# RWKV-7-style chunked recurrence with spatial gating and dense projections

A Trainium2 kernel in Tile, and a series of changes to it. Each change is traced through the code, then its result is given.

The kernel normalises 1088 tokens, projects them in 57 blocks by TensorE matmuls over 16 k-tiles of high and low operand parts, and combines a spatial gating unit with a chunked delta-rule recurrence before the output projection. `in_group` and `out_mm` issue the main matmuls and call `poll`, which steps the Python generators in `self.side` according to modelled engine clocks. For each of eight head pairs `front` builds `AR` and `KB`, and `wkv` builds `MK`, solves the triangular systems and walks 17 chunks of 64 tokens. Work buffers come from the `ufree` list, and PSUM tiles come from pools with one or two slots per tag. Flags fix the order in which dependent steps are issued, and semaphores derived from the tile accesses order them on the engines.

## The inputs

The reference program's inputs, by name, type and shape:

~~~text
x_prompt: float32 [1, 1024, 2048]
x_sample: float32 [1, 64, 2048]
state_b_wkv: float32 [1, 1, 16, 64, 64]
state_b_shift: float32 [1, 1, 1, 3200]
norm_g: float32 [1, 2048]
w_in: float32 [1, 2048, 7296]
w_out: float32 [1, 2048, 2048]
sgu_ln_g: float32 [1, 1024]
sgu_ln_b: float32 [1, 1024]
sgu_w: float32 [1, 8, 128, 128]
sgu_b: float32 [1, 8, 128]
shift_mu: float32 [1, 3200]
w0: float32 [1, 1024]
w2: float32 [1, 64, 1024]
a0: float32 [1, 1024]
a2: float32 [1, 64, 1024]
k_k: float32 [1, 1024]
k_a: float32 [1, 1024]
r_k: float32 [1, 16, 64]
gn_g: float32 [1, 1024]
gn_b: float32 [1, 1024]
final_g: float32 [2048]
~~~

## The kernel

This version passes the check below. Parts that the changes do not touch are left out, as marked.

~~~python
from collections import deque
import concourse.bass as bass
import concourse.tile as tile
from concourse import mybir
F32 = mybir.dt.float32
F16 = mybir.dt.float16
BF16 = mybir.dt.bfloat16
I32 = mybir.dt.int32
AF = mybir.ActivationFunctionType
ALU = mybir.AluOpType
AX = mybir.AxisListType
PSUM = bass.MemoryType.PSUM
DRAM = bass.MemoryType.DRAM
NP, NS = 1024, 64
NT = NP + NS
D = 2048
KT = 16
NB = 57
NPAIR = 8
NCH = 17
KAPPA = 0.6065306597126334
NORM_EPS = 1e-6
LN_EPS = 1e-5
GN_EPS = 64e-5
UW = 1112
NU = 11
MG = ((0, 364), (364, 364), (728, 360))
TG = ((0, 512), (512, 512), (1024, 64))
PASSES = ((0, 0), (0, 1), (1, 0))
V_MU, V_W0, V_A0, V_KK, V_KA, V_RK, V_GG, V_GB, V_SH, V_NG = 0, 25, 33, 41, 49, 57, 65, 73, 81, 106
NV = 122
HALF = ((0, 1, 2, 3, 4, 5, 6, 8), (7, 9, 10, 11, 12, 13, 14, 15))
MIXPOS = {m: (half, j) for half in range(2) for j, m in enumerate(HALF[half])}
HEADS = ((0, 0, 0), (64, 17, 15))
PE, DV, AC, PO, DM = range(5)
def next_stage(gen):
    for w in gen:
        if w == "stage":
            return
        yield w
class Builder:
    def __init__(self, tc, sb, ps_main, ps_big, ps_sm, ps_y, dram, a):
# ... lines 43 to 47 left out
        t = lambda shape, dt, name: sb.tile(shape, dt, name=name)
# ... lines 49 to 105 left out
        self.f_d = dram.tile([8, 128, NT], F32, name="f_d")
        self.mix_d = dram.tile([16, 128, NT], F32, name="mix_d")
# ... lines 108 to 115 left out
    def now(self):
        return self.clk[PE]
    def fin(self, eng, cost, dep=None):
        t = max(self.clk[eng], self.clk[PE] if dep is None else dep) + cost
        self.clk[eng] = t
        return t + 200
    def alloc(self):
        return self.ufree.popleft()
    def galloc(self, reserve=0):
        while len(self.ufree) <= reserve:
            yield
        return self.ufree.popleft()
    def free(self, *ids):
        self.ufree.extend(ids)
    def U(self, i, w=NT):
        return self.u[i][:, 0:w]
    def add(self, gen, front=False):
        if front:
            self.side.insert(0, [0, gen])
        else:
            self.side.append([0, gen])
    def poll(self):
        self.npoll += 1
        assert self.npoll < 60000, [(g.__name__, g.gi_frame.f_lineno) for _, g in self.side]
        for it in list(self.side):
            if it[0] > self.now:
                continue
            try:
                w = next(it[1])
                it[0] = self.now + 400 if w is None else w
            except StopIteration:
                self.side.remove(it)
    def spin(self):
        self.clk[PE] += 300
        self.poll()
    def wait(self, *flags):
        while any(f not in self.flags for f in flags):
            yield
    @staticmethod
    def width(ap):
        n = 1
        for s in ap.shape[1:]:
            n *= s
        return n
    def act(self, out, in_, func, scale=1.0, bias=0.0, accum=None, dep=None):
        kw = {} if accum is None else {"accum_out": accum}
        self.nc.scalar.activation(out, in_, func, bias=bias, scale=scale, **kw)
        cost = 230 + self.width(out) / 1.2
        if func not in (AF.Copy, AF.Square, AF.Identity) and func != self.func:
            self.func = func
            cost += 1300
        return self.fin(AC, cost, dep)
    def stt(self, out, in0, s, in1, op0, op1, dep=None):
        self.nc.vector.scalar_tensor_tensor(out, in0, s, in1, op0, op1)
        return self.fin(DV, 120 + self.width(out) / 0.96, dep)
    def tt(self, out, a, b, op, eng=None, dep=None):
        (eng or self.nc.vector).tensor_tensor(out, a, b, op)
        if eng is not None:
            return self.fin(PO, 100 + self.width(out) * 2.2, dep)
        return self.fin(DV, 70 + self.width(out) / 0.96, dep)
    def ts(self, out, a, s1, s2, op0, op1=None, eng=None, dep=None):
        e = eng or self.nc.vector
        if s2 is None:
            e.tensor_scalar(out, a, s1, None, op0)
        else:
            e.tensor_scalar(out, a, s1, s2, op0, op1)
        if eng is not None:
            return self.fin(PO, 150 + self.width(out) * 5, dep)
        return self.fin(DV, 100 + self.width(out) / 1.5, dep)
    def copy(self, out, a, dep=None):
        self.nc.vector.tensor_copy(out, a)
        return self.fin(DV, 70 + self.width(out) / 0.96, dep)
    def vtr(self, out, a, dep=None):
        self.nc.vector.transpose(out, a)
        return self.fin(DV, 70 + self.width(out) / 0.96, dep)
    def recip(self, out, a, dep=None):
        self.nc.vector.reciprocal(out, a)
        return self.fin(DV, 70 + self.width(out) * 6.3, dep)
    def mm(self, out, lhsT, rhs, start=True, stop=True):
        n = self.width(out)
        k, m = lhsT.shape[0], lhsT.shape[1]
        if lhsT.dtype == F32:
            c = 42 if k <= 32 else n * 4 / 2.4 + 5
            if 32 < k and m <= 64:
                c *= 0.73
        else:
            c = max(n / 2.4 + 3.3, 28)
        self.clk[PE] += c
        self.nc.tensor.matmul(out, lhsT, rhs, start=start, stop=stop)
    def tr(self, out, in_, n=128):
        self.clk[PE] += 112
        self.nc.tensor.transpose(out, in_, self.ident[0:n, 0:n])
    def dma(self, q, out, in_, size=1 << 20):
        q.dma_start(out, in_)
        self.clk[DM] = max(self.clk[DM], self.now) + size / 330.0
        return self.clk[DM] + 2500
    def bigt(self):
        return self.ps_big.tile([128, 512], F32, tag="big", name="bigp")
    def smt(self):
        return self.ps_sm.tile([128, 512], F32, tag="sm", name="smp")
    def vcol(self, base, i):
        return self.vec[:, base + i:base + i + 1]
    def ss_col(self, m):
        half, j = MIXPOS[m]
        return self.ssm[:, half, j:j + 1]
    def pow2(self, src, si, lo, hi):
        V = self.nc.vector
        V.tensor_single_scalar(si[:, 0:1], src.bitcast(I32), 24, ALU.logical_shift_right)
        V.tensor_scalar(si[:, 1:2], si[:, 0:1], -1, hi, ALU.mult, ALU.add)
        V.tensor_scalar(si[:, 2:3], si[:, 0:1], lo, None, ALU.add)
        V.tensor_single_scalar(si[:, 1:3], si[:, 1:3], 23, ALU.logical_shift_left)
        self.fin(DV, 400)
        return si[:, 1:2].bitcast(F32), si[:, 2:3].bitcast(F32)
    def total(self, cols, ones):
        pt = self.smt()
        n = cols.shape[1]
        for j in range(n):
            self.mm(pt[:, 0:1], ones, cols[:, j:j + 1], start=(j == 0), stop=(j == n - 1))
        return pt[:, 0:1]
    def load_consts(self):
        nc, a = self.nc, self.a
        nc.sync.dma_start(self.vec[:], a["vec"])
        nc.gpsimd.dma_start(self.ident[:], a["ident"])
        for i, e in enumerate((NORM_EPS, LN_EPS, GN_EPS)):
            nc.vector.memset(self.eps[:, i:i + 1], e)
        nc.vector.memset(self.ones16[:], 1.0)
        self.act(self.xs[:, 0, 0:1], self.eps[:, 0:1], AF.Sqrt)
    def load_consts2(self):
        nc, a = self.nc, self.a
        q = nc.gpsimd
        q.dma_start(self.mask[:], a["mask"])
        q.dma_start(self.bones[:], a["bones"])
        nc.gpsimd.memset(self.scm[:], 1.0)
        nc.gpsimd.memset(self.scm[:, 0:NT:64], 0.0)
        V = nc.vector
        V.tensor_scalar(self.omu[:], self.vec[:, V_MU:V_MU + 25], -1.0, 1.0, ALU.mult, ALU.add)
        V.tensor_scalar(self.nkk[:], self.vec[:, V_KK:V_KK + 8], -1.0, None, ALU.mult)
        V.tensor_scalar(self.oka[:], self.vec[:, V_KA:V_KA + 8], -1.0, 1.0, ALU.mult, ALU.add)
        V.tensor_tensor(self.mst[:], self.vec[:, V_MU:V_MU + 25], self.vec[:, V_SH:V_SH + 25], ALU.mult)
    def gscale(self):
        f, s16 = self.pwf[:, 0], self.pw16[:, 0]
        self.act(f[:, 2:8].bitcast(BF16)[:, 0:12], self.vec[:, V_NG:V_NG + 12], AF.Square, accum=f[:, 0:1])
        self.act(f[:, 2:8].bitcast(BF16)[:, 0:4], self.vec[:, V_NG + 12:V_NG + 16], AF.Square, accum=f[:, 1:2])
        self.nc.vector.tensor_copy(s16[:, 0:2], f[:, 0:2])
        p = self.total(s16[:, 0:2], self.ones16[:])
        self.sg, self.inv_h = self.pow2(p, self.pwi[:, 0], 56, 198)
    def x_load(self, i):
        n = 128 if i < 8 else 64
        self.xarr[i] = self.dma(self.nc.sync, self.xw[i % 4][0:n], self.a["x"][i * 128:i * 128 + n, :])
    def x_stat(self, i):
        n = 128 if i < 8 else 64
        while i not in self.xarr:
            yield
        yield self.xarr[i]
        x = self.xw[i % 4][0:n]
        xs = self.xs[0:n, i, :]
        if i == 0:
            for j in range(2):
                self.act(self.junk[:, 0:1024], x[:, j * 1024:(j + 1) * 1024], AF.Square, accum=xs[:, j:j + 1])
            self.gscale()
            self.tt(xs[:, 0:1], xs[:, 0:1], xs[:, 1:2], ALU.add)
        else:
            yield self.act(self.junk[0:n], x, AF.Square, accum=xs[:, 0:1]) - 400
        f = self.act(xs[:, 1:2], xs[:, 0:1], AF.Sqrt, scale=1.0 / D, bias=self.eps[0:n, 0:1])
        self.nc.vector.reciprocal(xs[:, 2:3], xs[:, 1:2])
        self.ts(xs[:, 3:4], xs[:, 2:3], self.sg[0:n], None, ALU.mult, dep=f)
    def x_scale(self, i, j):
        n = 128 if i < 8 else 64
        x = self.xw[i % 4][0:n, j * 1024:(j + 1) * 1024]
        self.xf[i, j] = self.stt(x, x, self.xs[0:n, i, 3:4], self.u[self.gb[j]][0:n, 0:1024], ALU.mult, ALU.mult)
        return
        yield
    def x_split(self, i, b):
        n = 128 if i < 8 else 64
        yield self.xf[i, b // 2]
        x = self.xw[i % 4][0:n]
        pt = self.bigt() if b % 2 else self.smt()
        for r in range(4):
            kt = b * 4 + r
            self.tr(pt[:, r * 128:r * 128 + n], x[:, kt * 128:kt * 128 + 128], n)
        pv = pt[:].rearrange("p (r t) -> p r t", r=4)[:, :, 0:n]
        hi = self.h[0][:, b * 4:b * 4 + 4, i * 128:i * 128 + n]
        lo = self.h[1][:, b * 4:b * 4 + 4, i * 128:i * 128 + n]
        f = self.act(hi, pv, AF.Copy)
        f = self.tt(lo, pv, hi, ALU.subtract, dep=f)
        if b == 3:
            self.flags.add(("x", i))
# ... lines 303 to 305 left out
    def startup(self, jobs):
        W = [self.wprep(jobs[i], i, jobs[3] if i == 0 else None) for i in range(3)]
        S, C, T = self.x_stat, self.x_scale, self.x_split
# ... lines 309 to 331 left out
    def after_x(self):
        yield from self.wait(("x", 8))
        self.free(*self.gb)
        while len(self.ufree) < 7:
            yield
        self.sgu_load()
    def raw_load(self, job, slots=None):
        src = self.a["w_in"][job[1]] if job[0] == "in" else self.a["w_out"][job[1], job[2]]
        if slots is None:
            t = self.dma(self.nc.sync, self.raw[:], src)
            h = [self.raw[:, j * 1024:(j + 1) * 1024] for j in range(2)]
        else:
            h = [self.u[i][:, 0:1024] for i in slots]
            for j in range(2):
                t = self.dma(self.nc.sync, h[j], src[:, j * 1024:(j + 1) * 1024], 1 << 19)
        self.raws[job] = (t, h, slots)
    def wset(self, idx):
        return idx if idx < 3 else {71: 2, 72: 0}.get(idx, (idx - 3) % 2)
    def wprep(self, job, idx, nxt):
# ... lines 351 to 370 left out
        if idx < 3:
            yield "stage"
        yield self.clk[DV] + 200
        for j in range(4):
            c = slice(j * 512, (j + 1) * 512)
            r = raw[j // 2][:, j % 2 * 512:j % 2 * 512 + 512]
            f = self.act(w[0][:, c], r, AF.Copy, scale=s)
            f2 = self.stt(w[1][:, c], r, s, w[0][:, c], ALU.mult, ALU.subtract, dep=f)
            yield f
        yield f2
        if slots is not None:
            self.free(*slots)
        if nxt is not None:
            self.raw_load(nxt)
        self.flags.add(("w", job))
    def in_group(self, blk, st, t0, n):
        if t0 == 0 and not 24 <= blk < 49:
            while not self.ufree:
                self.spin()
            self.gelu_buf[blk] = self.alloc()
        if t0 == 0 and 24 <= blk < 49:
            self.zb[blk] = self.zslot[self.zi % 2]
            self.zi += 1
            self.nc.gpsimd.memset(self.zb[blk][:, 0:1], 0.0)
        ps = self.ps_main.tile([128, 512], F32, tag="m", name="mp")
        w = self.wb[st]
        i = 0
        per = 2 if n > 256 else 3
        for kt in range(KT):
            for pw, ph in PASSES:
                self.mm(ps[:, 0:n], w[pw][:, kt * 128:(kt + 1) * 128], self.h[ph][:, kt, t0:t0 + n],
                        start=(i == 0), stop=(i == 47))
                i += 1
                if n > 64 and i % per == 0:
                    self.poll()
        inv = self.sc[st][:, 2:3]
        if 24 <= blk < 49:
            o, func = self.zb[blk][:, 1 + t0:1 + t0 + n], AF.Copy
        else:
            o, func = self.U(self.gelu_buf[blk])[:, t0:t0 + n], AF.Gelu if blk < 16 else AF.Silu
            if blk in self.late:
                func = AF.Copy
        self.evt = self.act(o, ps[:, 0:n], func, scale=inv)
    def z_mix(self, blk, out):
        nc = self.nc
        z = self.zb.pop(blk)
        i = blk - 24
        nc.gpsimd.tensor_copy(self.sh[:, 0, i:i + 1], z[:, 1024:1025])
        nc.gpsimd.tensor_copy(self.sh[:, 1, i:i + 1], z[:, 1088:1089])
        om = self.omu[:, i:i + 1]
        yield self.ts(out, z[:, 1:1 + NT], om, None, ALU.mult)
        f = self.stt(out, z[:, 0:NT], self.vcol(V_MU, i), out, ALU.mult, ALU.add)
        self.stt(out[:, NP:NP + 1], z[:, 1 + NP:2 + NP], om, self.mst[:, i:i + 1], ALU.mult, ALU.add)
        yield f + 150
    def block_done(self, blk):
        if 8 <= blk < 16:
            self.add(self.v_tok(blk, self.evt))
        elif blk < 8:
            pass
        elif blk < 24:
            self.add(self.a_out(blk - 16, self.evt))
        elif blk == 48:
            self.add(self.lora_in(self.evt))
        elif blk < 48:
            self.flags.add(("z", blk))
        else:
            self.flags.add(("gb", blk - 49))
    def v_tok(self, blk, t):
        s = self.gelu_buf.pop(blk)
        g = self.U(s)
        yield t
        if blk in self.late:
            for c in (slice(0, 512), slice(512, NT)):
                yield self.act(g[:, c], g[:, c], AF.Gelu) - 300
        for i0, ni in ((0, 4), (4, 4), (8, 1)):
            pt = self.bigt()
            n = 128 if i0 < 8 else 64
            for r in range(ni):
                self.tr(pt[0:n, r * 128:(r + 1) * 128], g[:, (i0 + r) * 128:(i0 + r) * 128 + n])
            dst = self.gv[0:n, i0:i0 + ni, (blk - 8) * 128:(blk - 7) * 128]
            src = pt[0:n, 0:ni * 128].rearrange("p (r f) -> p r f", r=ni)
            if i0 == 4:
                yield self.copy(dst, src)
            else:
                yield self.act(dst, src, AF.Copy)
        self.free(s)
        if blk == 15:
            self.add(self.sgu())
    def sgu_load(self):
        nc, a = self.nc, self.a
        self.lng, self.lnb, self.sgb, self.wt, *self.fo = (self.alloc() for _ in range(6))
        for s, nm in ((self.lng, "sgu_ln_g"), (self.lnb, "sgu_ln_b"), (self.sgb, "sgu_b")):
            self.dma(nc.sync, self.u[s][:, 0:1024], a[nm].partition_broadcast(128), 1 << 19)
        wt = self.u[self.wt][:, 0:1024]
        self.dma(nc.sync, wt, a["sgu_wt"], 1 << 19)
        wv = wt.rearrange("p (h i) -> p h i", h=8)
        nc.gpsimd.affine_select(wv, wv, [[0, 8], [1, 128]], ALU.is_ge, 0.0, base=0, channel_multiplier=-1)
        self.add(self.lora_scale())
    def sgu(self):
        nc = self.nc
        nc.gpsimd.memset(self.lnm[64:128, 8, :], 1.0)
        rows = lambda i: 128 if i < 8 else 64
        for i in range(9):
            n = rows(i)
            for j in range(2):
                nc.vector.bn_stats(self.lns[0:n, j], self.gv[0:n, i, j * 512:(j + 1) * 512])
            nc.vector.bn_aggr(self.lnm[0:n, i, 0:2], self.lns[0:n])
            yield self.fin(DV, 1350)
        f = self.act(self.lnm[:, :, 2:3], self.lnm[:, :, 1:2], AF.Sqrt, bias=self.eps[:, 1:2])
        yield self.recip(self.lnm[:, :, 3:4], self.lnm[:, :, 2:3], dep=f)
        for i in range(9):
            n = rows(i)
            g = self.gv[0:n, i, :]
            m = self.lnm[0:n, i, :]
            yield self.stt(g, g, m[:, 0:1], self.u[self.lng][0:n, 0:1024], ALU.subtract, ALU.mult)
            f = self.stt(g, g, m[:, 3:4], self.u[self.lnb][0:n, 0:1024], ALU.mult, ALU.add)
            yield f
        nc.gpsimd.dma_start(self.a["o_sgu"], self.gv[0:64, 8, :])
        wt, sgb = self.u[self.wt], self.u[self.sgb]
        for h in range(8):
            fo = self.U(self.fo[h % 2])
            for c0, m in ((0, 4), (4, 4), (8, 1)):
                pt = self.bigt()
                n = 128 if c0 < 8 else 64
                for r in range(m):
                    self.mm(pt[:, r * n:(r + 1) * n], self.gv[0:n, c0 + r, h * 128:(h + 1) * 128],
                            wt[0:n, h * 128:h * 128 + n])
                b = sgb[:, h * 128:h * 128 + n].unsqueeze(1).to_broadcast([128, m, n])
                f = self.tt(fo[:, c0 * 128:c0 * 128 + m * n].rearrange("p (r i) -> p r i", r=m),
                            pt[:, 0:m * n].rearrange("p (r i) -> p r i", r=m), b, ALU.add)
                yield f - 300
            nc.gpsimd.dma_start(self.f_d[h], fo)
        self.free(self.lng, self.lnb, self.sgb, self.wt, *self.fo)
        self.flags.add("f")
    def a_load(self, i):
        yield from self.wait("f")
        s = yield from self.galloc(1)
        self.fbuf[i] = s
        self.dma(self.nc.sync, self.U(s), self.f_d[i], 1 << 19)
    def a_out(self, i, t):
# ... lines 511 to 514 left out
        gu, sg, f = self.gelu_buf.pop(i), self.gelu_buf.pop(16 + i), self.fbuf.pop(i)
        yield self.tt(self.U(gu), self.U(gu), self.U(f), ALU.mult, eng=nc.gpsimd)
        yield self.tt(self.U(gu), self.U(gu), self.U(sg), ALU.mult)
        e = self.act(self.U(sg), self.U(gu), AF.Square, accum=self.ss_col(i))
        nc.scalar.dma_start(self.mix_d[i], self.U(gu))
        yield e
        self.free(gu, sg, f)
        self.flags.add(("mix", i))
    def lora_scale(self):
        nc = self.nc
        s = yield from self.galloc()
        L = self.u[s][:, 0:1024]
        for j in range(2):
            f = self.dma(nc.sync, L, self.a["lora"][j], 1 << 19)
            yield f
            yield self.act(self.junk[:, 0:1024], L, AF.Square, accum=self.pwf[:, 1 + j, 0:1])
        self.free(s)
        yield self.copy(self.pw16[:, 1:3, 0:1], self.pwf[:, 1:3, 0:1])
        self.lws = []
# ... lines 534 to 539 left out
    def lora_in(self, t):
# ... lines 541 to 547 left out
        yield self.act(self.U(j)[64:128], z[64:128], AF.Square, accum=self.pwf[64:128, 3, 0:1])
        self.free(j)
        yield self.copy(self.pw16[64:128, 3, 0:1], self.pwf[64:128, 3, 0:1])
        p = self.total(self.pw16[64:128, 3, 0:1], self.ones16[64:128, :])
        yield self.now + 200
# ... lines 553 to 558 left out
        for c in (slice(0, 544), slice(544, NT)):
            f = self.act(hw[0:64, 0, c], z[0:64, c], AF.Copy, scale=16384.0)
            yield self.stt(hw[64:128, 0, c], z[0:64, c], 16384.0, hw[0:64, 0, c], ALU.mult, ALU.subtract, dep=f)
            f = self.act(hw[64:128, 1, c], z[64:128, c], AF.Copy, scale=sa[64:128])
            yield self.stt(hw[0:64, 1, c], z[64:128, c], sa[64:128], hw[64:128, 1, c], ALU.mult, ALU.subtract, dep=f)
        self.free(s)
        self.flags.add("hw")
    def lora(self, half, out, bias):
        for t0, n in TG:
            pt = self.bigt()
            for p in range(2):
                self.mm(pt[:, 0:n], self.lwh[:, half, p, :], self.hw[:, half, t0:t0 + n], start=(p == 0), stop=(p == 1))
            f = self.act(out[:, t0:t0 + n], pt[:, 0:n], AF.Sigmoid, bias=bias, scale=self.linv[half])
            yield f - 500
        yield f
    def front(self, q):
        nc = self.nc
        P = self.pr[q]
        lw = self.lw
        nc.gpsimd.dma_start(self.st0[q % 2][:], self.a["state"][:, q, :])
        for j in range(2):
            f = self.dma(nc.gpsimd, lw[:, j], self.a["lora"][j, :, q * 128:(q + 1) * 128], 1 << 16)
        yield from self.wait("hw")
        yield f + 1000
        for j in range(2):
            f = self.act(self.lwh[:, j, 0], lw[:, j], AF.Copy, scale=self.lws[j][0])
            f = self.stt(self.lwh[:, j, 1], lw[:, j], self.lws[j][0], self.lwh[:, j, 0], ALU.mult, ALU.subtract, dep=f)
        yield f
        c = yield from self.galloc()
        C = self.U(c)
        yield from self.lora(0, C, self.vcol(V_W0, q))
        nc.vector.tensor_tensor_scan(C, self.scm[:], C, 0.0, ALU.mult, ALU.add)
        yield self.fin(DV, 2400)
        p = yield from self.galloc()
        PX = self.u[p][:, 0:NCH * 65].rearrange("p (c t) -> p c t", t=65)
        nc.gpsimd.memset(PX[:, :, 0:1], 1.0)
        v3 = lambda x: x.rearrange("p (c t) -> p c t", t=64)
        Pinv = v3(C)
        yield self.act(PX[:, :, 1:65], Pinv, AF.Exp, scale=-KAPPA)
        yield self.act(C, C, AF.Exp, scale=KAPPA)
        nc.gpsimd.tensor_copy(self.pc[q % 2][:].unsqueeze(2), PX[:, :, 64:65])
        ai = yield from self.galloc()
        aa = self.U(ai)
        yield from self.lora(1, aa, self.vcol(V_A0, q))
        yield from self.wait(("z", 32 + q))
        k = yield from self.galloc()
        K = self.U(k)
        yield from self.z_mix(32 + q, K)
        sq = yield from self.galloc()
        SQ = self.U(sq)
        yield self.act(SQ, K, AF.Square, scale=self.vcol(V_KK, q))
        for t0, n in TG:
            pt = self.bigt()
            self.mm(pt[:, 0:n], self.bones[:], SQ[:, t0:t0 + n])
            f = self.act(SQ[:, t0:t0 + n], pt[:, 0:n], AF.Ln)
            yield f - 300
        yield self.act(SQ, SQ, AF.Exp, scale=-0.5, dep=f)
        yield self.stt(SQ, SQ, 1e12, K, ALU.min, ALU.mult)
        t = yield from self.galloc()
        T = self.U(t)
        yield self.tt(T, SQ, aa, ALU.mult, eng=nc.gpsimd)
        yield self.ts(aa, aa, self.vcol(V_KA, q), self.oka[:, q:q + 1], ALU.mult, ALU.add)
        yield self.tt(K, K, aa, ALU.mult, eng=nc.gpsimd)
        self.free(ai)
        yield from self.wait(("z", 40 + q))
        v = yield from self.galloc()
        V = self.U(v)
        yield from self.z_mix(40 + q, V)
        P["v"] = v
        yield from self.wait(("z", 24 + q))
        r = yield from self.galloc()
        R = self.U(r)
        yield from self.z_mix(24 + q, R)
        yield from self.wait("f")
        if q > 0:
            yield from self.wait(("chain", q - 1))
        self.flags.add(("vt0", q))
        self.add(self.wkv(q), front=True)
        yield self.stt(self.AR[:, :, 0, :], v3(SQ), self.vcol(V_KK, q), PX[:, :, 0:64], ALU.mult, ALU.mult)
        self.free(sq)
        yield self.tt(self.AR[:, :, 1, :], v3(R), PX[:, :, 1:65], ALU.mult)
        self.free(p)
        nk = self.nkk[:, q:q + 1]
        for h in range(2):
            hp = slice(h * 64, h * 64 + 64)
            yield self.stt(self.KB[hp, :, 1 - h, :], v3(T)[hp], nk[hp], Pinv[hp], ALU.mult, ALU.mult)
            f = self.tt(self.KB[hp, :, h, :], v3(K)[hp], Pinv[hp], ALU.mult)
            yield f
        self.free(t, c)
        self.flags.add(("ark", q))
        self.ts(self.rkb[:], self.bones[:], self.vcol(V_RK, q), None, ALU.mult)
        yield self.tt(R, R, K, ALU.mult, eng=nc.gpsimd)
        self.free(k)
        yield from self.wait(("vt", q))
        for t0, n in TG:
            pt = self.bigt()
            self.mm(pt[:, 0:n], self.rkb[:], R[:, t0:t0 + n])
            f = self.tt(V[:, t0:t0 + n], pt[:, 0:n], V[:, t0:t0 + n], ALU.mult)
            yield f - 300
        self.free(r)
        self.flags.add(("bonus", q))
    def wkv(self, q):
        nc = self.nc
        P = self.pr[q]
        AR, KB, MK, KBt, VS = self.AR, self.KB, self.MK, self.KBt, self.VS
        v3 = self.U(P["v"]).rearrange("p (c t) -> p c t", t=64)
        for h in range(2):
            for i in range(2):
                for j in range(2):
                    p, o = h * 64 + i * 32, h * 64 + j * 32
                    yield self.vtr(VS[p:p + 32, :, o:o + 32], v3[o:o + 32, :, i * 32:i * 32 + 32])
        self.flags.add(("vt", q))
        yield from self.wait(("ark", q))
        for c in range(0, NCH, 4):
            m = min(4, NCH - c)
            for h in range(2):
                hp = slice(h * 64, h * 64 + 64)
                pt = self.bigt()
                for r in range(m):
                    self.mm(pt[:, r * 128:(r + 1) * 128], KB[hp, c + r].rearrange("p s t -> p (s t)"),
                            AR[hp, c + r].rearrange("p s t -> p (s t)"))
                e = (17, 0)[h] + c
                f = self.tt(MK[:, e:e + m, :], pt[:, 0:m * 128].rearrange("p (e c) -> p e c", c=128),
                            self.mask[:].unsqueeze(1).to_broadcast([128, m, 128]), ALU.mult)
                yield f - 400
        kf = KB.rearrange("p c s t -> p c (s t)")
        if q < 7:
            for i in range(0, 128, 32):
                for j in range(0, 128, 32):
                    yield self.vtr(KBt[i:i + 32, :, j:j + 32], kf[j:j + 32, :, i:i + 32])
        else:
            for c in range(0, NCH, 4):
                pt = self.bigt()
                m = min(4, NCH - c)
                for r in range(m):
                    self.tr(pt[:, r * 128:(r + 1) * 128], kf[:, c + r, :])
                f = self.act(KBt[:, c:c + m, :], pt[:, 0:m * 128].rearrange("p (c f) -> p c f", f=128), AF.Copy)
                yield f - 300
        self.flags.add(("kbfree", q))
        xi = yield from self.galloc()
        pi = yield from self.galloc()
        qi = yield from self.galloc()
        self.flags.add(("xal", q))
        X = self.u[xi][:, 0:1024].rearrange("p (t s) -> p t s", t=32)
        PR = self.u[pi][:, 0:1024]
        Q1 = self.u[qi][:, 0:1024].rearrange("p (e s) -> p e s", s=32)
        ent = lambda ap: ap.rearrange("p e t -> p t e")
        for p0, e0, c0 in ((0, 0, 0), (32, 0, 32), (64, 2, 0), (96, 2, 32)):
            yield self.vtr(X[p0:p0 + 32], ent(MK[p0:p0 + 32, e0:e0 + 32, c0:c0 + 32]))
        for i in range(1, 31):
            n = 31 - i
            pv = PR[:, 0:n * i].rearrange("p (a b) -> p a b", b=i)
            self.tt(pv, X[:, i + 1:32, i:i + 1].to_broadcast([128, n, i]),
                    X[:, i:i + 1, 0:i].to_broadcast([128, n, i]), ALU.mult)
            f = self.tt(X[:, i + 1:32, 0:i], X[:, i + 1:32, 0:i], pv, ALU.add)
            yield f
        nc.vector.memset(self.u[xi][:, 0:1024:33], 1.0)
        yield self.vtr(ent(Q1), X.rearrange("p t s -> p s t"))
        PT = PR.rearrange("p (e t) -> p e t", t=32)
        f = self.vtr(ent(PT), X)
        yield f
        for p0, e0, l0 in HEADS:
            self.act(MK[p0:p0 + 32, e0:e0 + NCH, 0:32], PT[p0:p0 + 32, l0:l0 + NCH, :], AF.Copy)
            f = self.copy(MK[p0 + 32:p0 + 64, e0:e0 + NCH, 32:64], PT[p0 + 32:p0 + 64, l0:l0 + NCH, :])
        yield max(f, self.clk[AC] + 200)
        for c0, m in ((0, 16), (16, 1)):
            pt = self.bigt()
            for c in range(c0, c0 + m):
                for p0, e0, l0 in HEADS:
                    self.mm(pt[p0 + 32:p0 + 64, (c - c0) * 32:(c - c0) * 32 + 32], MK[p0:p0 + 32, e0 + c, 32:64],
                            Q1[p0:p0 + 32, l0 + c, :])
            for p0, e0, l0 in HEADS:
                z = slice(p0 + 32, p0 + 64)
                f = self.act(PT[z, c0:c0 + m, :], pt[z, 0:m * 32].rearrange("p (e s) -> p e s", s=32), AF.Copy)
        yield f
        for c0, m in ((0, 16), (16, 1)):
            pt = self.bigt()
            for c in range(c0, c0 + m):
                for p0, e0, l0 in HEADS:
                    z = slice(p0 + 32, p0 + 64)
                    self.mm(pt[p0:p0 + 32, (c - c0) * 32:(c - c0) * 32 + 32], PT[z, c, :], MK[z, e0 + c, 32:64])
            for p0, e0, l0 in HEADS:
                f = self.act(MK[p0:p0 + 32, e0 + c0:e0 + c0 + m, 32:64],
                             pt[p0:p0 + 32, 0:m * 32].rearrange("p (e s) -> p e s", s=32), AF.Copy)
        yield f
        self.free(xi, pi, qi)
        self.flags.add(("xfr", q))
        pc = self.pc[q % 2]
        S = None
        yn = yield from self.galloc()
        P["yn"] = yn
        for c in [16] + list(range(16)):
            Sc = self.st0[q % 2][:] if c == 16 else S
            hs = [(slice(h * 64, h * 64 + 64), slice(64 - h * 64, 128 - h * 64), (17, 0)[h] + c) for h in range(2)]
            pa = self.smt()
            for hp, br, e in hs:
                self.mm(pa[br, 0:64], MK[hp, e, 0:64], VS[hp, c, hp], start=True, stop=Sc is None)
            if Sc is not None:
                for hp, br, e in hs:
                    self.mm(pa[br, 0:64], AR[hp, c, 0, :], Sc[hp, :], start=False, stop=True)
            sar = self.sar[c % 2]
            f = self.copy(sar[:], pa[:, 0:64])
            if Sc is not None:
                self.ts(self.t1[c % 2][:], Sc, pc[:, c:c + 1], None, ALU.mult, eng=nc.gpsimd)
            yield f
            pb = self.smt()
            for hp, br, e in hs:
                self.mm(pb[br, 0:64], MK[br, e, 0:64], sar[br, :])
            f = self.act(VS[64:128, c, 0:64], pb[64:128, 0:64], AF.Copy)
            f2 = self.copy(VS[0:64, c, 64:128], pb[0:64, 0:64])
            yield max(f, f2)
            pu = self.smt()
            for h in range(2):
# ... lines 772 to 778 left out
            if c in (16, 0):
                yb = [self.ps_y.tile([128, 512], F32, tag=f"y{h}", name=f"yps{h}") for h in range(2)]
# ... lines 781 to 795 left out
            else:
                S = Sn[:]
# ... lines 798 to 819 left out
    def gn_sample(self, q):
        s = yield from self.galloc()
        y = self.yns[:].rearrange("p (i h f) -> p i h f", i=1, h=2)
        yield from self.gn_stat([y[:, :, h, :] for h in range(2)], y,
                                self.u[s][0:64, 0:128].rearrange("p (i h f) -> p i h f", i=1, h=2), self.gss, 64, 1)
        self.free(s)
        self.flags.add(("yns", q))
    def post(self, q):
        nc = self.nc
        P = self.pr[q]
# ... lines 830 to 833 left out
        YN, SQ = v4(self.u[P["yn"]][:]), v4(self.u[s][:])
# ... lines 835 to 856 left out
    def galloc7(self, staging=False):
        F = self.flags
# ... lines 859 to 871 left out
    def mix_prep(self, half, slots):
# ... lines 873 to 884 left out
        for j in range(8):
# ... lines 886 to 900 left out
            R = self.U(stg)
# ... lines 902 to 908 left out
    def mix_stage(self, half):
        for j in range(8):
            while len(self.mstg) >= 2:
                yield
            stg = yield from (self.galloc7(j < 3) if half == 0 else self.galloc())
            self.mstg[half, j] = (stg, self.dma(self.nc.gpsimd, self.U(stg), self.mix_d[HALF[half][j]], 1 << 19))
    def out_mm(self, half, ps, c, t, w, kts, start=True, stop=True):
        mt = self.mixT[half]
        i = 0
        for kt in kts:
            while kt not in mt:
                self.spin()
            for pm, pw in PASSES:
                self.mm(ps[:, c * 256:(c + 1) * 256], mt[kt][pm][:, t * 128:(t + 1) * 128],
                        w[pw][:, kt * 256:(kt + 1) * 256], start=start and i == 0, stop=stop and kt == 7 and pm == 1)
                i += 1
                if i % 4 == 0:
                    self.poll()
    def acc_view(self, g):
        return self.big[:, g * 2048:(g + 1) * 2048].rearrange("p (t n) -> p t n", n=256)
    def out_scale(self, half, st):
        inv = self.sc[st][:, 4:5]
        self.ts(inv, self.sci[st][:, 2:3].bitcast(F32), self.minv[half], None, ALU.mult)
    def out_add(self, g, st, t, nt, ps):
        a = self.acc_view(g)[:, t:t + nt, :]
        while ("acc", g) not in self.flags:
            self.spin()
        return self.stt(a, ps[:, 0:nt * 256].rearrange("p (t n) -> p t n", n=256), self.sc[st][:, 4:5], a,
                        ALU.mult, ALU.add)
    def out_first(self, st):
        w = self.wb[st]
        for t0 in (0, 4):
            ps = [self.ps_main.tile([128, 512], F32, tag="m", name="mp") for _ in range(2)]
# ... lines 942 to 952 left out
    def out_part(self, half, g, st, t, nt):
        ps = self.ps_main.tile([128, 512], F32, tag="m", name="mp")
        for r in range(nt):
            self.out_mm(half, ps, r, t + r, self.wb[st], range(8))
        return self.out_add(g, st, t, nt, ps)
    def out_group(self, half, g, st):
        self.out_scale(half, st)
        for t in range(0, 8, 2):
            if t == 6:
                self.out_sample(g, self.wb[st], self.mixT[half], self.sc[st][:, 4:5])
            f = self.out_part(half, g, st, t, 2)
            if half == 1:
                self.add(self.final(t, 2, g, f))
# ... lines 966 to 978 left out
    def out_sample(self, g, w, mt, inv):
        ps = self.ps_main.tile([128, 512], F32, tag="m", name="mp")
        for j in range(2):
            i = 0
            for kt in range(8):
                for pw, pm in PASSES:
                    self.mm(ps[:, j * 64:(j + 1) * 64], w[pw][:, kt * 256 + j * 128:kt * 256 + j * 128 + 128],
                            mt[kt][pm][:, NP:NT], start=(i == 0), stop=(i == 23))
                    i += 1
        a = self.accs[:, 2 * g:2 * g + 2, :]
        self.stt(a, ps[:, 0:128].rearrange("p (j t) -> p j t", t=64), inv, a, ALU.mult, ALU.add)
    def acc_load(self):
        nc = self.nc
        self.accs = self.big[:, 16384:17408].rearrange("p (j t) -> p j t", t=64)
        yield from self.wait(("mixT", 0))
        for g in range(8):
            self.dma(nc.gpsimd, self.acc_view(g), self.a["x"][0:NP, g * 256:(g + 1) * 256].rearrange("(t p) n -> p t n", p=128))
            if g == 0:
                nc.gpsimd.dma_start(self.accs, self.a["xts"])
            self.flags.add(("acc", g))
            yield self.now + 10000
    def fg_load(self):
# ... lines 1001 to 1003 left out
        W = self.u[self.fs[1]]
# ... lines 1005 to 1040 left out
    def final_s(self):
# ... lines 1042 to 1045 left out
        SQ = self.u[s][:, 0:1024].rearrange("p (j t) -> p j t", t=64)
        W = self.u[w]
# ... lines 1048 to 1142 left out
def kernel_body(tc, args):
    from contextlib import ExitStack
    with ExitStack() as ctx:
        p = lambda name, bufs, **kw: ctx.enter_context(tc.tile_pool(name=name, bufs=bufs, **kw))
        sb = p("sb", 1)
        pm = p("pm", 2, space=PSUM)
        pb = p("pb", 2, space=PSUM)
        psm = p("psm", 2, space=PSUM)
        psy = p("psy", 1, space=PSUM)
        dram = p("dr", 1, space=DRAM)
        with tc.manual_schedule():
            Builder(tc, sb, pm, pb, psm, psy, dram, args).run()
_OUT = {"o_y": (NP, D), "o_ys": (128, 16, 64), "o_sgu": (64, 1024), "o_sp": (8, 128, 64), "o_ss": (8, 128, 64),
# ... lines 1156 to 1184 left out
def kernel(**inputs):
# ... lines 1186 to 1190 left out
    args = {n: nc.dram_tensor(n, v.shape, mybir.dt.from_np(v.dtype), kind="ExternalInput").ap()
            for n, v in arrays.items()}
    for n, shape in _OUT.items():
        args[n] = nc.dram_tensor(n, shape, F32, kind="ExternalOutput").ap()
# ... lines 1195 to 1204 left out
~~~

## The check

Each version is built for the chip and then run in the instruction-level simulator with its race detector on. The run must end, and the outputs must be finite and agree with the reference within bounds. A version can fail by a data race (a PSUM bank conflict among them), a semaphore race, a deadlock, NaN or inf, wrong values, a read of memory that it has not written, or a refusal by the build. The simulator fills memory that was never written with NaN and refuses most reads of bytes that still belong to an earlier tile. Tile gives a tile its slot at its first write; tiles of one tag take their slots in the order in which the code first writes them, while other ready work may be reordered; a deadlock over slots is found when the kernel is built.

## Change 1, to the kernel above

~~~diff
--- before.py
+++ after.py
@@ -187,7 +187,7 @@
         return self.fin(DV, 70 + self.width(out) / 0.96, dep)
     def vtr(self, out, a, dep=None):
         self.nc.vector.transpose(out, a)
-        return self.fin(DV, 70 + self.width(out) / 0.96, dep)
+        return self.fin(DV, 1140, dep)
     def recip(self, out, a, dep=None):
         self.nc.vector.reciprocal(out, a)
         return self.fin(DV, 70 + self.width(out) * 6.3, dep)
@@ -616,9 +616,9 @@
         yield self.stt(SQ, SQ, 1e12, K, ALU.min, ALU.mult)
         t = yield from self.galloc()
         T = self.U(t)
-        yield self.tt(T, SQ, aa, ALU.mult, eng=nc.gpsimd)
+        yield self.tt(T, SQ, aa, ALU.mult)
         yield self.ts(aa, aa, self.vcol(V_KA, q), self.oka[:, q:q + 1], ALU.mult, ALU.add)
-        yield self.tt(K, K, aa, ALU.mult, eng=nc.gpsimd)
+        yield self.tt(K, K, aa, ALU.mult)
         self.free(ai)
         yield from self.wait(("z", 40 + q))
         v = yield from self.galloc()
@@ -647,7 +647,7 @@
         self.free(t, c)
         self.flags.add(("ark", q))
         self.ts(self.rkb[:], self.bones[:], self.vcol(V_RK, q), None, ALU.mult)
-        yield self.tt(R, R, K, ALU.mult, eng=nc.gpsimd)
+        yield self.tt(R, R, K, ALU.mult)
         self.free(k)
         yield from self.wait(("vt", q))
         for t0, n in TG:
@@ -661,12 +661,20 @@
         nc = self.nc
         P = self.pr[q]
         AR, KB, MK, KBt, VS = self.AR, self.KB, self.MK, self.KBt, self.VS
-        v3 = self.U(P["v"]).rearrange("p (c t) -> p c t", t=64)
-        for h in range(2):
-            for i in range(2):
-                for j in range(2):
-                    p, o = h * 64 + i * 32, h * 64 + j * 32
-                    yield self.vtr(VS[p:p + 32, :, o:o + 32], v3[o:o + 32, :, i * 32:i * 32 + 32])
+        v = self.U(P["v"])
+        for c in range(0, 16, 4):
+            pt = self.bigt()
+            for r in range(4):
+                self.tr(pt[:, r * 128:(r + 1) * 128], v[:, (c + r) * 64:(c + r) * 64 + 128])
+            pv = pt[:].rearrange("p (c f) -> p c f", f=128)
+            self.act(VS[0:64, c:c + 4, 0:64], pv[0:64, :, 0:64], AF.Copy)
+            f = self.act(VS[64:128, c + 1:c + 5, 64:128], pv[64:128, :, 64:128], AF.Copy)
+            yield f - 300
+        pt = self.bigt()
+        self.tr(pt[0:64, 0:128], v[:, 1024:1088])
+        self.mm(pt[64:128, 0:128], v[:, 0:64], self.ident[:])
+        self.act(VS[0:64, 16, 0:64], pt[0:64, 0:64], AF.Copy)
+        self.act(VS[64:128, 0, 64:128], pt[64:128, 64:128], AF.Copy)
         self.flags.add(("vt", q))
         yield from self.wait(("ark", q))
         for c in range(0, NCH, 4):
@@ -681,19 +689,13 @@
                 f = self.tt(MK[:, e:e + m, :], pt[:, 0:m * 128].rearrange("p (e c) -> p e c", c=128),
                             self.mask[:].unsqueeze(1).to_broadcast([128, m, 128]), ALU.mult)
                 yield f - 400
-        kf = KB.rearrange("p c s t -> p c (s t)")
-        if q < 7:
-            for i in range(0, 128, 32):
-                for j in range(0, 128, 32):
-                    yield self.vtr(KBt[i:i + 32, :, j:j + 32], kf[j:j + 32, :, i:i + 32])
-        else:
-            for c in range(0, NCH, 4):
-                pt = self.bigt()
-                m = min(4, NCH - c)
-                for r in range(m):
-                    self.tr(pt[:, r * 128:(r + 1) * 128], kf[:, c + r, :])
-                f = self.act(KBt[:, c:c + m, :], pt[:, 0:m * 128].rearrange("p (c f) -> p c f", f=128), AF.Copy)
-                yield f - 300
+        for c in range(0, NCH, 4):
+            pt = self.bigt()
+            m = min(4, NCH - c)
+            for r in range(m):
+                self.tr(pt[:, r * 128:(r + 1) * 128], KB[:, c + r].rearrange("p s t -> p (s t)"))
+            f = self.act(KBt[:, c:c + m, :], pt[:, 0:m * 128].rearrange("p (c f) -> p c f", f=128), AF.Copy)
+            yield f - 300
         self.flags.add(("kbfree", q))
         xi = yield from self.galloc()
         pi = yield from self.galloc()
~~~

The change fills `VS` and `KBt` by TensorE transposes through `bigt` tiles, moves three GpSimd products to VectorE and sets a fixed `vtr` cost. Two things are to be checked: whether the overlapping 128-column windows and the tail put every chunk of both heads in its former place in `VS`, and whether `tr` and `mm` into the two halves of one `pt` each deliver the transposed `v`.

`tr` puts `v[f, (c+r)*64+p]` at `pt[p, r*128+f]`. Partitions 0–63 hold chunk `c+r`, and columns 0–63 of them go to head 0. Partitions 64–127 hold chunk `c+r+1`, and columns 64–127 go to `VS[64:128, c + 1:c + 5, 64:128]`, head 1. With `c` at 0, 4, 8 and 12 this covers chunks 0–15 of head 0 and 1–16 of head 1; the last window ends at 960 + 128 = 1088, which is `NT`. The tail adds chunk 16 of head 0 and chunk 0 of head 1, so every element has its former index.

In the tail, `tr` fills partitions 0–63 from `v[:, 1024:1088]`, and `mm` forms `v[:, 0:64]` transposed times the identity on partitions 64–127. By the Trainium skill's PSUM page a starting matmul clears written bits only in the quadrants it writes, and neither accumulates, so both halves stand.

Each `pt` is filled and read with no yield in between. `("vt", q)` follows the last read of `v`, and `front` waits on it before overwriting `V`. `KBt` keeps its index `KB[b, c, a]`.

Verdict: it passes the check.

Result: the version passed the check.

## Change 2, to the kernel above

~~~diff
--- before.py
+++ after.py
@@ -247,6 +247,8 @@
         q.dma_start(self.bones[:], a["bones"])
         nc.gpsimd.memset(self.scm[:], 1.0)
         nc.gpsimd.memset(self.scm[:, 0:NT:64], 0.0)
+        for s in self.st0 + self.S:
+            nc.gpsimd.memset(s[:], 0.0)
         V = nc.vector
         V.tensor_scalar(self.omu[:], self.vec[:, V_MU:V_MU + 25], -1.0, 1.0, ALU.mult, ALU.add)
         V.tensor_scalar(self.nkk[:], self.vec[:, V_KK:V_KK + 8], -1.0, None, ALU.mult)
@@ -442,17 +444,13 @@
         if blk in self.late:
             for c in (slice(0, 512), slice(512, NT)):
                 yield self.act(g[:, c], g[:, c], AF.Gelu) - 300
-        for i0, ni in ((0, 4), (4, 4), (8, 1)):
-            pt = self.bigt()
-            n = 128 if i0 < 8 else 64
-            for r in range(ni):
-                self.tr(pt[0:n, r * 128:(r + 1) * 128], g[:, (i0 + r) * 128:(i0 + r) * 128 + n])
-            dst = self.gv[0:n, i0:i0 + ni, (blk - 8) * 128:(blk - 7) * 128]
-            src = pt[0:n, 0:ni * 128].rearrange("p (r f) -> p r f", r=ni)
-            if i0 == 4:
-                yield self.copy(dst, src)
-            else:
-                yield self.act(dst, src, AF.Copy)
+        g3 = g.rearrange("p (c t) -> p c t", t=64)
+        for tq in range(4):
+            for fq in range(4):
+                p, o = tq * 32, (blk - 8) * 128 + fq * 32
+                n = 9 if tq < 2 else 8
+                yield self.vtr(self.gv[p:p + 32, 0:n, o:o + 32],
+                               g3[fq * 32:fq * 32 + 32, tq // 2:NCH:2, tq % 2 * 32:tq % 2 * 32 + 32])
         self.free(s)
         if blk == 15:
             self.add(self.sgu())
~~~

The change has `v_tok` write `gv` by sixteen `vtr` calls straight from `g`, and zeroes the `st0` and `S` tiles in `load_consts2`. Two things are to be checked: whether the strided chunk slices of `g3` put each token and feature in its former place in `gv`, and whether every block's `vtr` writes are issued before `sgu`, added after block 15, reads `gv`.

Token `tq*32+a` of row tile `i` is column `i*128+tq*32+a` of `g`, which in `g3` is chunk `2*i + tq//2`, column `tq % 2 * 32 + a`. The slice `tq // 2:NCH:2` yields chunks 0 to 16, nine of them, for `tq` 0 and 1, and chunks 1 to 15, eight, for `tq` 2 and 3; `n` matches. Each 32×32 transpose moves feature `fq*32+b` to column `o+b`, so `gv` keeps its layout. Rows 64–127 of tile 8 stay unwritten, and `sgu` reads only 64 rows there.

The first `bn_stats` pair reads all 1024 features, hence all eight blocks. `add` appends each `v_tok`, `poll` walks the list from the front, and every `vtr` yields the modelled `clk[DV]` plus 200, a clock that only rises. Of two waiting `v_tok`s, the one that stepped first has the earlier wake time, and within one poll the one added first steps first.

The unchanged `if blk == 15:` already counts on block 15 being added last. It therefore takes no second `vtr` step before each earlier block still in its `vtr` calls takes one. The earlier blocks have the lead of block 15's own matmuls, about 20 µs and at least 48 polls, in which a late block can take its two `Gelu` steps, and all need sixteen `vtr` steps. `self.add(self.sgu())` comes after them.

Verdict: it passes the check.

Result: the version passed the check.

## Change 3, on top of change 2

~~~diff
--- before.py
+++ after.py
@@ -247,8 +247,6 @@
         q.dma_start(self.bones[:], a["bones"])
         nc.gpsimd.memset(self.scm[:], 1.0)
         nc.gpsimd.memset(self.scm[:, 0:NT:64], 0.0)
-        for s in self.st0 + self.S:
-            nc.gpsimd.memset(s[:], 0.0)
         V = nc.vector
         V.tensor_scalar(self.omu[:], self.vec[:, V_MU:V_MU + 25], -1.0, 1.0, ALU.mult, ALU.add)
         V.tensor_scalar(self.nkk[:], self.vec[:, V_KK:V_KK + 8], -1.0, None, ALU.mult)
~~~

The change removes the loop in `load_consts2` that zeroes the `st0` and `S` tiles. Two things are to be checked: whether every element of `st0` and `self.S` that `wkv` reads has been written earlier by the `state` DMA or by the chain itself, and whether slot placement and instruction order stay valid when those later writes become the tiles' first.

`front` opens with `nc.gpsimd.dma_start(self.st0[q % 2][:], self.a["state"][:, q, :])`, whose destination is the whole tile, and the same generator adds `self.wkv(q)` only later. `S` starts as `None` in each `wkv` and in the lines printed is bound only by `S = Sn[:]` inside the chain. The `mm` on `Sc[hp, :]` and the `ts` into `self.t1[c % 2][:]` both stand under `if Sc is not None:`. Together they read all 128 partitions and 64 columns. An element that the chain never wrote would have stayed zero in every chunk of the version it starts from and given a wrong state, so the zeros supply nothing; the kernel above, which has no such loop, passes too.

Pool `sb` has `bufs` 1. In the version it starts from, the loop writes all these tiles first, back to back, while every one of them is still to be used. Each therefore has a slot of its own, and a later first write waits for no release among them.

Without the loop, the write-after-write edges from the memsets vanish. The read of `st0` still depends on the DMA, and each read of `S` still depends on the write of `Sn` one chunk earlier.

Verdict: it passes the check.

Result: the version passed the check.

## Change 4, to the kernel above

~~~diff
--- before.py
+++ after.py
@@ -629,6 +629,11 @@
         r = yield from self.galloc()
         R = self.U(r)
         yield from self.z_mix(24 + q, R)
+        RP = PX[:, :, 1:65]
+        yield self.tt(RP, v3(R), RP, ALU.mult, eng=nc.gpsimd)
+        yield self.tt(R, R, K, ALU.mult, eng=nc.gpsimd)
+        yield self.tt(K, K, C, ALU.mult, eng=nc.gpsimd)
+        self.free(c)
         yield from self.wait("f")
         if q > 0:
             yield from self.wait(("chain", q - 1))
~~~

The change adds three GpSimd products in `front`, written in place over `PX[:, :, 1:65]`, `R` and `K`, and a `self.free(c)` before the wait on `"f"`. Two things are to be checked: whether `PX`, `R` and `K` hold the operands that the later writes of `self.AR`, `self.KB` and `R` require, and whether `c` enters `ufree` exactly once, after the last read through `Pinv`.

`tt(RP, v3(R), RP, ...)` leaves R·P in `PX[:, :, 1:65]`, and the next two products leave R·K in `R` and K·Pinv in `K`. The unchanged lines below apply the factors again. `self.AR[:, :, 0, :]` multiplies by `PX[:, :, 0:64]`, where 63 of 64 columns now hold R·P in place of P. `self.AR[:, :, 1, :]` becomes R·K·R·P, and `self.KB[hp, :, h, :]` becomes K·Pinv·Pinv.

`self.free(c)` runs while `Pinv`, a view of `C`, still has four `KB` writes to feed, and `self.free(t, c)` appends `c` a second time, so `ufree` can hand one buffer to two owners. This second fault needs another taker; `AR` and `KB` are wrong in every pair without it.

In `MK` the kept entries had Pinv·P of at most 1. Now in the entries from `K` a whole Pinv is left over, up to exp(0.6065·64), about 7e16. The normalised `SQ` also carries R, so the solve and the step through `Sc` lose their bound. `pa`, `sar`, `pb` and `S` feed one another over the chunks, and their sums can leave the fp32 range in a `smt` tile, which then holds inf or NaN.

Verdict: it produces NaN or inf.

Result: the version produced NaN or inf.

~~~text
NonfiniteError: smp_4969 has 8 nonfinite elements, 0.09765625%
~~~
